# Transformer block: retention heads, forget-gate attention, adaptive modulation, convolutional GEGLU

A Trainium2 kernel in Tile, and a series of changes to it. Each change is traced through the code, then its result is given.

The kernel projects modulated activations for four retention heads and eight forget-gate attention heads, multiplies both by `w_out`, and ends with a gated convolutional feed-forward layer. Most matrix products run on TensorE as sums of high and low F32R parts, while ScalarE and VectorE evacuate PSUM and, with GPSIMD, split operands and normalise. Retention is software-pipelined: `at` files steps under integer times in `todo`, and `emit(t)` writes out the steps of time t in `RANK` order between projection pieces. Scratch tiles come from `sp`, where each tag has a fixed number of slots, and data passes through the DRAM tiles `mixR`, `cum_d` and `gates`. The framework derives the waits between conflicting tile accesses from the order in which the code reads and writes tiles.

## The inputs

The reference program's inputs, by name, type and shape:

~~~text
x: float32 [1, 1024, 1024]
c: float32 [1, 1024]
w_ada: float32 [1, 1024, 6144]
b_ada: float32 [1, 6144]
w_in: float32 [1, 1024, 3592]
b_f: float32 [1, 8]
w_out: float32 [1, 1024, 1024]
ln1_g: float32 [1, 1024]
ln1_b: float32 [1, 1024]
w_up: float32 [1, 1024, 5632]
conv_w: float32 [1, 3, 5632]
conv_b: float32 [1, 5632]
w_down: float32 [1, 2816, 1024]
ln2_g: float32 [1, 1024]
ln2_b: float32 [1, 1024]
~~~

## The kernel

This version passes the check below.

~~~python
from contextlib import ExitStack
import concourse.bass as bass
import concourse.tile as tile
from concourse import mybir
from concourse.masks import make_identity
from concourse._compat import with_exitstack
F32 = mybir.dt.float32
F32R = mybir.dt.float32r
BF16 = mybir.dt.bfloat16
I32 = mybir.dt.int32
AF = mybir.ActivationFunctionType
ALU = mybir.AluOpType
P = 128
S = 1024
D = 1024
NT = S // P
ND = D // P
FH = 8
RH = 4
DFF = 2816
NFF = DFF // P
ALPHA = 2.0 ** 0.25
LN_EPS = 1e-5
GN_EPS = 1e-6
BIG = 1e30
@with_exitstack
def kernel_body(
    ctx: ExitStack,
    tc: tile.TileContext,
    x: bass.AP,
    xT: bass.AP,
    cT: bass.AP,
    ada1: bass.AP,
    ada2: bass.AP,
    b_cols: bass.AP,
    b_rows: bass.AP,
    w_ret: bass.AP,
    w_v: bass.AP,
    b_f: bass.AP,
    w_qk: bass.AP,
    w_out: bass.AP,
    ln1_cols: bass.AP,
    ln_rows: bass.AP,
    w_up: bass.AP,
    conv: bass.AP,
    w_down: bass.AP,
    trig: bass.AP,
    decay: bass.AP,
    rcols: bass.AP,
    out: bass.AP,
):
    nc = tc.nc
    PS = bass.MemoryType.PSUM
    cp = ctx.enter_context(tc.tile_pool(name="cp", bufs=1))
    sp = ctx.enter_context(tc.tile_pool(name="sp", bufs=1))
    dp = ctx.enter_context(tc.tile_pool(name="dp", bufs=1, space=bass.MemoryType.DRAM))
    NB = {"H": 16, "VM": 10, "R": 3, "X": 16, "S": 2, "T": 4}
    def slot(tag, shape, dtype, name):
        return sp.tile(shape, dtype, tag=tag, bufs=NB[tag], name=name)
    def tmp(shape, dtype, name):
        return sp.tile(shape, dtype, tag="T", bufs=4, name=name)
    def small(shape, name):
        return sp.tile(shape, F32, tag="s", bufs=24, name=name)
    def f(ap):
        return ap.bitcast(F32)
    ident = cp.tile([P, P], F32, tag="ident", name="ident")
    make_identity(nc, ident)
    identb = cp.tile([P, P], BF16, tag="identb", name="identb")
    nc.vector.tensor_copy(identb, ident)
    epsc = cp.tile([P, 1], F32, tag="epsc", name="epsc")
    nc.vector.memset(epsc, LN_EPS)
    ones = cp.tile([P, P], F32, tag="ones", name="ones")
    nc.vector.memset(ones, 1.0)
    maskb = cp.tile([P, P], BF16, tag="maskb", name="maskb")
    nc.gpsimd.memset(maskb, 0.0)
    nc.gpsimd.affine_select(
        out=maskb, in_=maskb, pattern=[[-1, P]], compare_op=ALU.is_ge,
        fill=BIG, base=0, channel_multiplier=1,
    )
    tri = cp.tile([P, P], F32, tag="tri", name="tri")
    nc.gpsimd.memset(tri, 1.0)
    nc.gpsimd.affine_select(
        out=tri, in_=tri, pattern=[[1, P]], compare_op=ALU.is_ge,
        fill=0.0, base=0, channel_multiplier=-1,
    )
    cs = cp.tile([P, ND], F32, tag="cs", name="cs")
    nc.sync.dma_start(cs, cT)
    bcol = cp.tile([P, 4, ND], F32, tag="bcol", name="bcol")
    nc.sync.dma_start(bcol, b_cols)
    cse = small([P, ND], "cse")
    nc.scalar.activation(cse, cs, AF.Exp, scale=-1.0)
    nc.vector.tensor_scalar(out=cse, in0=cse, scalar1=1.0, scalar2=None, op0=ALU.add)
    nc.vector.reciprocal(cse, cse)
    nc.vector.tensor_tensor(out=cs, in0=cs, in1=cse, op=ALU.mult)
    for i in (0, 2):
        nc.vector.tensor_scalar(
            out=bcol[:, i, :], in0=bcol[:, i, :], scalar1=1.0, scalar2=None, op0=ALU.add
        )
    mod2 = cp.tile([P, 2, ND], F32, tag="mod2", name="mod2")
    g_row = cp.tile([P, D], F32, tag="g_row", name="g_row")
    def rsqrt(y, t, n, name):
        nc.vector.tensor_scalar(
            out=y.bitcast(I32), in0=t.bitcast(I32), scalar1=-0.5,
            scalar2=float(0x5F3759DF), op0=ALU.mult, op1=ALU.add,
        )
        w = small([P, n], f"w{name}")
        for _ in range(3):
            if n == 1:
                nc.vector.scalar_tensor_tensor(
                    out=w, in0=y, scalar=t, in1=y, op0=ALU.mult, op1=ALU.mult
                )
            else:
                nc.vector.tensor_tensor(out=w, in0=y, in1=y, op=ALU.mult)
                nc.vector.tensor_tensor(out=w, in0=w, in1=t, op=ALU.mult)
            nc.vector.tensor_scalar(
                out=w, in0=w, scalar1=-0.5, scalar2=1.5, op0=ALU.mult, op1=ALU.add
            )
            nc.vector.tensor_tensor(out=y, in0=y, in1=w, op=ALU.mult)
    ps = ctx.enter_context(tc.tile_pool(name="ps", bufs=1, space=PS))
    def bank2(name):
        return ps.tile([P, 1024], F32, tag="A", bufs=2, name=name)
    def bank(name):
        return ps.tile([P, 512], F32, tag="B", bufs=4, name=name)
    def bcast_rows(src, n):
        return bass.AP(tensor=src.tensor, offset=src.offset, ap=[[0, P], [1, n]])
    gates = dp.tile([2, D], F32, tag="gates", name="gates")
    def mod_part(m, k, st):
        if k == 0:
            st["acc"] = slot("VM", [P, D], F32, f"macc{m}")
        acc = st["acc"]
        a = st["a"]
        if k == 0:
            nc.vector.tensor_scalar(
                out=acc, in0=a, scalar1=cs[:, 0:1], scalar2=None, op0=ALU.mult
            )
        else:
            nc.vector.scalar_tensor_tensor(
                out=acc, in0=a, scalar=cs[:, k:k + 1], in1=acc,
                op0=ALU.mult, op1=ALU.add,
            )
    def mod_end(m, acc):
        if m < 2:
            pt = bank(f"mc{m}")
            for j in range(ND):
                nc.tensor.matmul(
                    pt[:, j:j + 1], acc[:, j * P:(j + 1) * P], ones[:, 0:1],
                    start=True, stop=True,
                )
            nc.vector.tensor_tensor(
                out=mod2[:, m, :], in0=pt[:, :ND], in1=bcol[:, 2 + m, :], op=ALU.add
            )
            return
        row = slot("R", [1, D], F32, f"grow{m}")
        nc.sync.dma_start(row, b_rows[m - 2:m - 1, :])
        for n in range(2):
            sl = slice(n * 512, (n + 1) * 512)
            pt = bank(f"mr{m}_{n}")
            nc.tensor.matmul(pt[0:1, :], ones[:, 0:1], acc[:, sl], start=True, stop=True)
            nc.vector.tensor_tensor(
                out=row[:, sl], in0=row[:, sl], in1=pt[0:1, :], op=ALU.add
            )
        nc.sync.dma_start(gates[m - 2:m - 1, :], row)
    hhi, hlo = [], []
    def ret_w(h, j, raw):
        tag = "X" if h % 2 == 0 else "VM"
        w = slot(tag, [P, 2, 512], F32R, f"wr{h}_{j}")
        nc.scalar.copy(w[:, 0, :], raw)
        eng = nc.vector if h == 1 else nc.gpsimd
        eng.tensor_tensor(out=w[:, 1, :], in0=raw, in1=f(w[:, 0, :]), op=ALU.subtract)
        return w
    def three(pt, ahi, alo, whi, wlo, start, stop):
        nc.tensor.matmul(pt, ahi, whi, start=start, stop=False)
        nc.tensor.matmul(pt, ahi, wlo, start=False, stop=False)
        nc.tensor.matmul(pt, alo, whi, start=False, stop=stop)
    blk = tc.block(name='r', schedule_with_timeline_sim=True)
    blk.__enter__()
    fa = [bank2(f"fa{i}") for i in range(2)]
    first = [fa[0][:, :512], fa[0][:, 512:], fa[1][:, :512], fa[1][:, 512:]]
    first += [bank(f"fb{i}") for i in range(3)]
    m1 = bank("m1")
    w0 = []
    mod1 = cp.tile([P, ND, 2], F32, tag="mod1", name="mod1")
    DIRECT = {0: 2, 1: 2}
    def h_slice(j):
        a = [slot("VM", [P, 4, 256], F32, f"ada1_{j}_{k}") for k in range(2)]
        for k in range(2):
            nc.sync.dma_start(a[k], ada1[j, :, 4 * k:4 * k + 4, :])
        xt = slot("VM" if j < 6 else "S", [P, S], F32, f"xt{j}")
        nc.sync.dma_start(xt, xT[j * P:(j + 1) * P, :])
        raw = slot("R", [P, 512], F32, f"wrr0_{j}")
        nc.sync.dma_start(raw, w_ret[0, :, j, :])
        w0.append(ret_w(0, j, raw))
        acc = tmp([P, 256], F32, f"acc1_{j}")
        for k in range(ND - DIRECT.get(j, 0)):
            src = a[k // 4][:, k % 4, :]
            if k == 0:
                nc.vector.tensor_scalar(
                    out=acc, in0=src, scalar1=cs[:, 0:1], scalar2=None, op0=ALU.mult
                )
            else:
                nc.vector.scalar_tensor_tensor(
                    out=acc, in0=src, scalar=cs[:, k:k + 1], in1=acc,
                    op0=ALU.mult, op1=ALU.add,
                )
        return a, acc, xt
    def h_mod(j, a, acc, xt):
        pt = m1[:, 2 * j:2 * j + 2]
        for i in range(2):
            sl = slice(i * P, (i + 1) * P)
            n = DIRECT.get(j, 0)
            for k in range(ND - n, ND):
                nc.tensor.matmul(
                    pt[:, i:i + 1], a[k // 4][:, k % 4, sl], cs[:, k:k + 1],
                    start=(k == ND - n), stop=False,
                )
            nc.tensor.matmul(pt[:, i:i + 1], acc[:, sl], ones[:, 0:1],
                             start=(n == 0), stop=True)
        for i in range(2):
            nc.scalar.activation(
                mod1[:, j, i:i + 1], pt[:, i:i + 1], AF.Identity, bias=bcol[:, i, j:j + 1]
            )
        hi = slot("H", [P, S], F32R, f"hhi{j}")
        lo = slot("H", [P, S], F32R, f"hlo{j}")
        sc, sh = mod1[:, j, 0:1], mod1[:, j, 1:2]
        nc.scalar.activation(hi, xt, AF.Identity, scale=sc, bias=sh)
        nc.scalar.activation(xt, xt, AF.Identity, scale=sc, bias=sh)
        nc.gpsimd.tensor_tensor(out=lo, in0=xt, in1=f(hi), op=ALU.subtract)
        hhi.append(hi)
        hlo.append(lo)
    hs = [h_slice(0), h_slice(1), h_slice(2)]
    h_mod(0, *hs[0])
    h_mod(1, *hs[1])
    for j in range(ND):
        if j + 3 < ND:
            hs.append(h_slice(j + 3))
        hi, lo = hhi[j], hlo[j]
        for c in range(7):
            if c == 3 and j + 2 < ND:
                h_mod(j + 2, *hs[j + 2])
            t = hi[:, c * P:(c + 1) * P]
            nc.tensor.matmul(first[c], t, w0[j][:, 0, :], start=(j == 0), stop=False)
            nc.tensor.matmul(first[c], t, w0[j][:, 1, :], start=False, stop=False)
        for c in range(7):
            nc.tensor.matmul(first[c], lo[:, c * P:(c + 1) * P], w0[j][:, 0, :],
                             start=False, stop=(j == ND - 1))
    tr = slot("S", [P, 2, NT, 64], F32, "trig")
    nc.sync.dma_start(tr, trig)
    dec = slot("S", [P, RH, P], F32, "dec")
    nc.sync.dma_start(dec, decay)
    rc = cp.tile([P, 3, RH], F32, tag="rc", name="rc")
    nc.sync.dma_start(rc, rcols)
    bfb = cp.tile([P, FH], F32, tag="bfb", name="bfb")
    nc.sync.dma_start(bfb, bcast_rows(b_f, FH))
    lnc = cp.tile([P, 2, ND], F32, tag="lnc", name="lnc")
    nc.sync.dma_start(lnc, ln1_cols)
    cw = cp.tile([P, 2 * NFF, 4], F32, tag="cw", name="cw")
    nc.sync.dma_start(cw, conv)
    mixR = dp.tile([RH, P, S], F32, tag="mixR", name="mixR")
    def ret_load(h, j, ws):
        raw = slot("R", [P, 2, 512], F32, f"wrr{h}_{j}")
        nc.sync.dma_start(raw, w_ret[h, :, j:j + 2, :])
        ws.append(ret_w(h, j, raw[:, 0, :]))
        ws.append(ret_w(h, j + 1, raw[:, 1, :]))
    def ret_proj(h, c, ws, part, pt):
        if part == 0:
            pt = bank2(f"rp{h}_{c}")[:, :512]
        for j in range(4 * part, 4 * part + 4):
            three(pt, hhi[j][:, c * P:(c + 1) * P], hlo[j][:, c * P:(c + 1) * P],
                  ws[j][:, 0, :], ws[j][:, 1, :], j == 0, j == ND - 1)
        return pt
    def ret_evac(h, c, pt, st):
        row = st["st"][c // 2][:, c % 2, :]
        nc.scalar.copy(row, pt)
        qk = row[:, 0:256].rearrange("p (a b d) -> p a b d", a=2, b=2)
        cos = tr[:, 0, c, :]
        sb = tr[:, 1, c, :].unsqueeze(1).to_broadcast([P, 2, 64])
        t2 = slot("R", [P, 2, 2, 64], F32, f"rt{h}_{c}")
        nc.gpsimd.tensor_tensor(out=t2[:, :, 0, :], in0=qk[:, :, 1, :], in1=sb, op=ALU.mult)
        nc.gpsimd.tensor_tensor(out=t2[:, :, 1, :], in0=qk[:, :, 0, :], in1=sb, op=ALU.mult)
        nc.vector.tensor_tensor(
            out=qk, in0=qk, in1=cos.unsqueeze(1).unsqueeze(1).to_broadcast([P, 2, 2, 64]),
            op=ALU.mult,
        )
        nc.vector.tensor_tensor(
            out=qk[:, :, 0, :], in0=qk[:, :, 0, :], in1=t2[:, :, 0, :], op=ALU.subtract
        )
        nc.vector.tensor_tensor(
            out=qk[:, :, 1, :], in0=qk[:, :, 1, :], in1=t2[:, :, 1, :], op=ALU.add
        )
    def ret_a(h, c, st):
        row = st["st"][c // 2][:, c % 2, :]
        pq = bank(f"pq{h}_{c}")
        nc.tensor.transpose(pq[:, 0:128], row[:, 0:P], ident)
        nc.tensor.transpose(pq[:, 128:256], row[:, P:2 * P], ident)
        qkT = tmp([P, 256], F32, f"qkT{h}_{c}")
        nc.scalar.copy(qkT, pq[:, 0:256])
        st["qkT", c] = qkT
        if c < NT - 1:
            kz = sp.tile([P, P], F32, tag="kz", bufs=2, name=f"kz{h}_{c}")
            nc.vector.tensor_scalar(
                out=kz, in0=row[:, P:2 * P], scalar1=rc[:, 0, h:h + 1], scalar2=None,
                op0=ALU.mult,
            )
            st["kz"] = kz
    def ret_b(h, c, st):
        row = st["st"][c // 2][:, c % 2, :]
        qkT, v = st["qkT", c], row[:, 2 * P:3 * P]
        pS = bank(f"pS{h}_{c}")
        nc.tensor.matmul(pS[:, 0:128], qkT[:, 128:256], qkT[:, 0:128], start=True, stop=True)
        if c < NT - 1:
            nc.tensor.matmul(pS[:, 128:256], st["kz"], v, start=True, stop=True)
        sT = sp.tile([P, P], F32, tag="sT", bufs=2, name=f"sT{h}_{c}")
        nc.vector.tensor_tensor(out=sT, in0=pS[:, 0:128], in1=dec[:, h, :], op=ALU.mult)
        st["sT"] = sT
        if c < NT - 1:
            R = sp.tile([P, P], F32, tag="Rs", bufs=3, name=f"R{h}_{c}")
            if c == 0:
                nc.vector.tensor_copy(R, pS[:, 128:256])
            else:
                nc.vector.scalar_tensor_tensor(
                    out=R, in0=st["R"][-1], scalar=rc[:, 1, h:h + 1], in1=pS[:, 128:256],
                    op0=ALU.mult, op1=ALU.add,
                )
            st["R"].append(R)
    def ret_c(h, c, st):
        row = st["st"][c // 2][:, c % 2, :]
        q, v = row[:, 0:P], row[:, 2 * P:3 * P]
        po = bank(f"po{h}_{c}")
        nc.tensor.matmul(po[:, 0:128], st["sT"], v, start=True, stop=(c == 0))
        if c > 0:
            nc.tensor.matmul(
                po[:, 0:128], st["qkT", c][:, 0:128], st["R"][c - 1], start=False, stop=True
            )
        bs = small([P, 6], f"bs{h}_{c}")
        nc.vector.bn_stats(out=bs, in_=po[:, 0:128])
        nc.scalar.copy(q, po[:, 0:128])
        nc.vector.bn_aggr(out=st["mv"][:, c, :], in_=bs)
    def ret_swish(h, c, st):
        row = st["st"][c // 2][:, c % 2, :]
        k, g = row[:, P:2 * P], row[:, 3 * P:4 * P]
        nc.scalar.activation(k, g, AF.Tanh, scale=0.5)
        nc.vector.scalar_tensor_tensor(
            out=g, in0=k, scalar=1.0, in1=g, op0=ALU.add, op1=ALU.mult
        )
    def ret_norm(h, st):
        t = small([P, NT], f"gt{h}")
        nc.vector.tensor_scalar(
            out=t, in0=st["mv"][:, :, 1], scalar1=rc[:, 2, h:h + 1], scalar2=None,
            op0=ALU.mult,
        )
        nc.vector.tensor_scalar(
            out=t, in0=t, scalar1=rc[:, 2, h:h + 1], scalar2=GN_EPS,
            op0=ALU.mult, op1=ALU.add,
        )
        r = small([P, NT], f"gr{h}")
        rsqrt(r, t, NT, f"g{h}")
        nc.vector.tensor_scalar(
            out=r, in0=r, scalar1=rc[:, 2, h:h + 1], scalar2=0.5, op0=ALU.mult, op1=ALU.mult
        )
        st["r"] = r
    def ret_gate(h, c, st):
        row = st["st"][c // 2][:, c % 2, :]
        o, g = row[:, 0:P], row[:, 3 * P:4 * P]
        nc.vector.tensor_scalar(
            out=o, in0=o, scalar1=st["mv"][:, c, 0:1], scalar2=st["r"][:, c:c + 1],
            op0=ALU.subtract, op1=ALU.mult,
        )
        nc.gpsimd.tensor_tensor(out=o, in0=o, in1=g, op=ALU.mult)
    def ret_out(h, half, st):
        pt = bank(f"py{h}_{half}")
        for i in range(4):
            c = half * 4 + i
            nc.tensor.transpose(
                pt[:, i * P:(i + 1) * P], st["st"][c // 2][:, c % 2, 0:P], ident
            )
        for q in range(2):
            yt = tmp([P, 256], F32, f"yt{h}_{half}_{q}")
            nc.scalar.copy(yt, pt[:, q * 256:(q + 1) * 256])
            s0 = half * 512 + q * 256
            nc.sync.dma_start(mixR[h, :, s0:s0 + 256], yt)
    wv = []
    def v_load(j):
        raw = slot("R", [P, 2, 520], F32, f"wvr{j}")
        nc.sync.dma_start(raw, w_v[:, j:j + 2, :])
        for i in range(2):
            w = slot("X", [P, 2, 520], F32R, f"wv{j + i}")
            nc.scalar.copy(w[:, 0, :], raw[:, i, :])
            nc.gpsimd.tensor_tensor(
                out=w[:, 1, :], in0=raw[:, i, :], in1=f(w[:, 0, :]), op=ALU.subtract
            )
            wv.append(w)
    sts = []
    def ret_state(h):
        sts.append({
            "st": [slot("X", [P, 2, 512], F32, f"rst{h}_{i}") for i in range(4)],
            "mv": sp.tile([P, NT, 2], F32, tag="mv", bufs=2, name=f"mv{h}"),
            "R": [],
        })
    mst = {}
    A0, N0, O0, O1 = 3, 5, 5, 9
    todo, ends = {}, {}
    def at(t, fn, h, c):
        todo.setdefault(t, []).append((fn, h, c))
    for n in range(RH * NT):
        h, c = divmod(n, NT)
        ta = max(2 * n + A0, 2 * NT - 2 + n)
        late = ta == 2 * n + A0
        tb = ta + 1
        t_c = tb + (2 if late else 1)
        at(t_c, ret_c, h, c)
        ends[h] = t_c
        at(tb, ret_b, h, c)
        at(ta, ret_a, h, c)
        at(t_c + 1, ret_swish, h, c)
    for h in range(RH):
        t = max(2 * NT * (h + 1) + N0, ends[h] + 1)
        at(t, ret_norm, h, None)
        for c in range(NT):
            at(t + 1 + c, ret_gate, h, c)
        at(t + O0, ret_out, h, 0)
        at(t + O1, ret_out, h, 1)
    RANK = (ret_c, ret_b, ret_a, ret_swish, ret_norm, ret_gate, ret_out)
    def emit(t):
        for fn, h, c in sorted(todo.pop(t, []), key=lambda e: RANK.index(e[0])):
            if c is None:
                fn(h, sts[h])
            else:
                fn(h, c, sts[h])
    def mod_load(n):
        m, k = divmod(n, ND)
        if m < 4:
            mst["next"] = slot("R", [P, D], F32, f"ada2_{m}_{k}")
            nc.sync.dma_start(mst["next"], ada2[m, k])
    def mod_piece(n):
        m, k = divmod(n, ND)
        if m < 4:
            mst["a"] = mst["next"]
            mod_load(n + 1)
            mod_part(m, k, mst)
            if k == ND - 1:
                mod_end(m, mst["acc"])
    ret_state(0)
    for c in range(7):
        ret_evac(0, c, first[c], sts[0])
    ws, nws = w0, []
    for j in range(0, ND, 2):
        ret_load(1, j, nws)
    mod_load(0)
    for m in range(NT - 1, RH * NT):
        h, c = divmod(m, NT)
        if c == 0:
            ret_state(h)
            ws, nws = nws, []
        pt = ret_proj(h, c, ws, 0, None)
        emit(2 * m)
        ret_proj(h, c, ws, 1, pt)
        ret_evac(h, c, pt, sts[h])
        emit(2 * m + 1)
        if m >= NT:
            mod_piece(m - NT)
        if h > 0 and 3 <= c < 7:
            if h < RH - 1:
                ret_load(h + 1, 2 * (c - 3), nws)
            else:
                v_load(2 * (c - 3))
    def fox_w(h):
        raw = slot("R", [P, ND, P], F32, f"wqkr{h}")
        nc.sync.dma_start(raw, w_qk[h])
        whi = slot("X", [P, ND, P], F32R, f"wqh{h}")
        wlo = slot("X", [P, ND, P], F32R, f"wql{h}")
        nc.scalar.copy(whi, raw)
        for q in range(2):
            sl = slice(4 * q, 4 * q + 4)
            nc.vector.tensor_tensor(
                out=wlo[:, sl, :], in0=raw[:, sl, :], in1=f(whi[:, sl, :]), op=ALU.subtract
            )
        return whi, wlo
    L = cp.tile([P, NT, FH], F32, tag="L", name="L")
    V2 = [slot("VM", [P, NT, P], F32R, f"V2_{h}") for h in range(FH)]
    cum_d = dp.tile([64, P], F32, tag="cum_d", name="cum_d")
    def v_proj(c, n):
        n0, n1 = (0, 256) if n == 0 else (256, 520)
        pt = bank2(f"vp{c}_{n}") if c % 2 else bank(f"vp{c}_{n}")
        for j in range(ND):
            three(pt[:, :n1 - n0], hhi[j][:, c * P:(c + 1) * P],
                  hlo[j][:, c * P:(c + 1) * P],
                  wv[j][:, 0, n0:n1], wv[j][:, 1, n0:n1], j == 0, j == ND - 1)
        if n == 1:
            nc.vector.tensor_tensor(
                out=L[:, c, :], in0=pt[:, 256:264], in1=bfb, op=ALU.add
            )
        for i in range(4):
            h = 4 * n + i
            a, b = (0, 64) if h % 2 == 0 else (64, 0)
            nc.scalar.copy(V2[h][:, c, a:a + 64], pt[:, i * 64:(i + 1) * 64])
            nc.vector.tensor_tensor(
                out=V2[h][:, c, b:b + 64], in0=pt[:, i * 64:(i + 1) * 64],
                in1=f(V2[h][:, c, a:a + 64]), op=ALU.subtract,
            )
    def lt(name):
        return sp.tile([P, NT, FH], F32, tag="lt", bufs=4, name=name)
    def log_forget():
        e = lt("le")
        nc.scalar.activation(e, L, AF.Abs)
        nc.scalar.activation(e, e, AF.Exp, scale=-1.0)
        z = lt("lz")
        nc.vector.tensor_scalar(out=z, in0=e, scalar1=2.0, scalar2=None, op0=ALU.add)
        nc.vector.reciprocal(z, z)
        nc.vector.tensor_tensor(out=z, in0=z, in1=e, op=ALU.mult)
        z2 = lt("lz2")
        nc.vector.tensor_tensor(out=z2, in0=z, in1=z, op=ALU.mult)
        nc.vector.tensor_scalar(
            out=e, in0=z2, scalar1=1.0 / 17.0, scalar2=1.0 / 15.0, op0=ALU.mult, op1=ALU.add
        )
        for k in (13, 11, 9, 7, 5, 3, 1):
            nc.vector.tensor_tensor(out=e, in0=e, in1=z2, op=ALU.mult)
            nc.vector.tensor_scalar(
                out=e, in0=e, scalar1=1.0 / k, scalar2=None, op0=ALU.add
            )
        nc.vector.scalar_tensor_tensor(
            out=e, in0=e, scalar=2.0, in1=z, op0=ALU.mult, op1=ALU.mult
        )
        nc.vector.tensor_scalar(out=L, in0=L, scalar1=0.0, scalar2=None, op0=ALU.min)
        nc.vector.tensor_tensor(out=L, in0=L, in1=e, op=ALU.subtract)
        Lp = lt("lp")
        nc.vector.memset(Lp[:, 0, :], 0.0)
        for c in range(1, NT):
            nc.vector.tensor_tensor(
                out=Lp[:, c, :], in0=Lp[:, c - 1, :], in1=L[:, c - 1, :], op=ALU.add
            )
        return Lp
    def cum_forget(Lp):
        pc = bank("pcum")
        nc.tensor.matmul(pc[:, :64], tri, L.rearrange("p c h -> p (c h)"),
                         start=True, stop=False)
        nc.tensor.matmul(pc[:, :64], ones, Lp.rearrange("p c h -> p (c h)"),
                         start=False, stop=True)
        cum = lt("cum")
        cumr = cum.rearrange("p c h -> p (c h)").rearrange("p (h c) -> p h c", h=FH)
        nc.vector.tensor_copy(cumr, pc[:, :64].rearrange("p (c h) -> p h c", h=FH))
        return cum
    def cum_store(cum):
        pc = bank("pcumT")
        nc.tensor.transpose(pc[:64, :P], cum.rearrange("p c h -> p (c h)"), ident)
        cumT = tmp([64, P], F32, "cumT")
        nc.vector.tensor_copy(cumT, pc[:64, :P])
        nc.sync.dma_start(cum_d, cumT)
    for q in range(2 * NT):
        n, c = 1 - q // NT, q % NT
        v_proj(c, n)
        emit(2 * RH * NT + q)
        if q % 2 == 0:
            mod_piece(RH * NT - NT + q // 2)
        if q == 3:
            w = fox_w(0)
        if q == 8:
            Lp = log_forget()
        if q == 12:
            cum = cum_forget(Lp)
            nw = fox_w(1)
        if q == 14:
            cum_store(cum)
    blk.__exit__(None, None, None)
    mixF = {}
    def fox_alloc(h):
        t = {n: slot("X", [P, S], F32R, f"{n}{h}") for n in ("qh", "ql", "ks")}
        t["nb"] = slot("X" if h < 2 else "VM", [P, S], F32, f"nb{h}")
        nc.sync.dma_start(t["nb"], bass.AP(
            tensor=cum_d.tensor, offset=cum_d.offset + h * S, ap=[[0, P], [1, S]]))
        return t
    def fox_proj(h, w, T, t, part):
        whi, wlo = w
        qh, ql, ks = T["qh"], T["ql"], T["ks"]
        sl = slice(t * 512, (t + 1) * 512)
        if part == 0:
            T["pt"] = bank(f"qk{h}_{t}")
        pt = T["pt"]
        for j in (2 * part, 2 * part + 1):
            nc.tensor.matmul(pt, whi[:, j, :], hhi[j][:, sl], start=(j == 0), stop=False)
            nc.tensor.matmul(pt, whi[:, j, :], hlo[j][:, sl], start=False, stop=False)
            nc.tensor.matmul(
                pt, wlo[:, j, :], hhi[j][:, sl], start=False, stop=(j == ND - 1)
            )
        if part == 3:
            nc.scalar.activation(qh[:64, sl], pt[:64], AF.Copy, scale=-0.125)
            nc.scalar.copy(ks[:64, sl], pt[64:])
            nc.vector.scalar_tensor_tensor(
                out=ql[:64, sl], in0=pt[:64], scalar=-0.125, in1=f(qh[:64, sl]),
                op0=ALU.mult, op1=ALU.subtract,
            )
            nc.vector.tensor_tensor(
                out=ks[64:, sl], in0=pt[64:], in1=f(ks[:64, sl]), op=ALU.subtract
            )
            nc.scalar.copy(qh[64:, sl], f(qh[:64, sl]))
            nc.vector.tensor_copy(ql[64:, sl], f(ql[:64, sl]))
    def fox_scores(h, i, T):
        qh, ql, ks, nb = T["qh"], T["ql"], T["ks"], T["nb"]
        span = (i + 1) * P
        tag = "S" if i % 2 == 0 else "R" if h < FH - 1 else "VM"
        Ssb = slot(tag, [P, S], F32, f"S{h}_{i}")
        cuts = [(0, min(max(span, 256), 512))]
        if span > 512:
            cuts.append((512, max(span, 768)))
        mn = small([P, 1], f"mn{h}_{i}")
        qs = slice(i * P, (i + 1) * P)
        pt = bank2(f"ps{h}_{i}")
        for k0, k1 in cuts:
            last = k0 <= i * P < k1
            nc.tensor.matmul(pt[:, k0:k1], qh[:, qs], ks[:, k0:k1], start=True, stop=False)
            nc.tensor.matmul(pt[:, k0:k1], ql[:, qs], ks[:, k0:k1],
                             start=False, stop=not last)
            if last:
                nc.tensor.matmul(pt[:, i * P:(i + 1) * P], identb, maskb,
                                 start=False, stop=True)
        nc.vector.tensor_tensor_reduce(
            out=Ssb[:, :span], in0=pt[:, :span], in1=nb[:, :span], scale=1.0, scalar=3e38,
            op0=ALU.add, op1=ALU.min, accum_out=mn,
        )
        den = small([P, 1], f"dn{h}_{i}")
        nc.scalar.activation(
            Ssb[:, :span], Ssb[:, :span], AF.Exp, scale=-1.0, bias=mn, accum_out=den,
        )
        nc.vector.reciprocal(den, den)
        nc.gpsimd.tensor_tensor(
            out=Ssb[:, :span], in0=Ssb[:, :span], in1=den.to_broadcast([P, span]),
            op=ALU.mult,
        )
        return Ssb
    PT = {}
    def fox_turn(h, i, Ssb):
        g, qo = divmod(i, 2)
        nkb = 2 * g + 2
        if qo == 0:
            PT[h, g] = [[slot("X", [P, 4, 256], F32R, f"pt{h}_{g}_{t}_{u}") for u in range(2)]
                        for t in range((nkb + 3) // 4)]
            for u in range(2):
                nc.vector.memset(
                    f(PT[h, g][(nkb - 1) // 4][u][:, (nkb - 1) % 4, 0:128]), 0.0)
        for t in range((i + 4) // 4):
            kbs = range(4 * t, min(4 * t + 4, i + 1))
            n = len(kbs)
            pt = bank(f"pt{h}_{i}_{t}")
            for kb in kbs:
                nc.tensor.transpose(
                    pt[:, (kb % 4) * P:(kb % 4 + 1) * P], Ssb[:, kb * P:(kb + 1) * P], ident
                )
            src = pt[:, :n * P].rearrange("p (k q) -> p k q", q=P)
            dh = PT[h, g][t][0][:, :n, qo * P:(qo + 1) * P]
            dl = PT[h, g][t][1][:, :n, qo * P:(qo + 1) * P]
            nc.scalar.copy(dh, src)
            nc.vector.tensor_tensor(out=dl, in0=src, in1=f(dh), op=ALU.subtract)
    def fox_pv(h, g):
        odd = h % 2
        nkb = 2 * g + 2
        pts = PT.pop((h, g))
        pv = bank(f"pv{h}_{g}")
        for kb in range(nkb):
            for u in range(2):
                nc.tensor.matmul(
                    pv[:, :256], V2[h][:, kb, :], pts[kb // 4][u][:, kb % 4, :],
                    start=(kb == 0 and u == 0), stop=(kb == nkb - 1 and u == 1),
                )
        a, b = (0, 64) if not odd else (64, 0)
        dst = mixF[h // 4, g // 2][a:a + 64, (h // 2) % 2, (g % 2) * 256:(g % 2) * 256 + 256]
        nc.scalar.copy(dst, pv[b:b + 64, :256])
        nc.vector.tensor_tensor(out=dst, in0=pv[a:a + 64, :256], in1=dst, op=ALU.add)
    AB = cp.tile([P, 2, ND], F32, tag="AB", name="AB")
    nc.vector.tensor_tensor(out=AB, in0=lnc, in1=mod2[:, 0:1, :].to_broadcast([P, 2, ND]),
                            op=ALU.mult)
    nc.vector.tensor_tensor(out=AB[:, 1, :], in0=AB[:, 1, :], in1=mod2[:, 1, :], op=ALU.add)
    def ln_stats(acc, nm):
        bs = small([P, 2, 6], f"lbs{nm}")
        for n in range(2):
            nc.vector.bn_stats(out=bs[:, n, :], in_=acc[:, n * 512:(n + 1) * 512])
        mv = small([P, 2], f"lmv{nm}")
        nc.vector.bn_aggr(out=mv, in_=bs)
        r = small([P, 1], f"lr{nm}")
        nc.scalar.activation(r, mv[:, 1:2], AF.Sqrt, bias=epsc)
        nc.vector.reciprocal(r, r)
        return mv[:, 0:1], r
    def layer_norm_(acc, nm):
        mu, r = ln_stats(acc, nm)
        nb_ = small([P, 1], f"lnb{nm}")
        nc.vector.scalar_tensor_tensor(
            out=nb_, in0=mu, scalar=-1.0, in1=r, op0=ALU.mult, op1=ALU.mult
        )
        nc.scalar.activation(acc, acc, AF.Identity, scale=r, bias=nb_)
    accs = []
    h2 = {}
    lrow = {}
    def residual(i):
        if i % 4 == 0:
            for k in range(2):
                lrow[k] = slot("X" if i == 0 else "H", [P, D], F32, f"lrow{k}_{i}")
                nc.sync.dma_start(lrow[k], bcast_rows(ln_rows[k], D))
                nc.scalar.activation(lrow[k], lrow[k], AF.Copy, scale=ALPHA)
        nc.gpsimd.tensor_tensor(out=accs[i], in0=accs[i], in1=lrow[0], op=ALU.mult)
        nc.gpsimd.tensor_tensor(out=accs[i], in0=accs[i], in1=lrow[1], op=ALU.add)
    def h2_tiles(i):
        half, q0 = i // 4, (i % 4) * P
        acc = accs[i]
        if i % 4 == 0:
            for jp in range(4):
                for u in range(2):
                    h2[jp, half, u] = slot("X", [P, 2, 512], F32R, f"h2_{jp}_{half}_{u}")
        for q in range(2):
            pt = bank(f"nT{i}_{q}")
            for b in range(4):
                j = 4 * q + b
                nc.tensor.transpose(pt[:, b * P:(b + 1) * P], acc[:, j * P:(j + 1) * P], ident)
            for jp in range(2 * q, 2 * q + 2):
                t_ = tmp([P, 2, P], F32, f"hf{i}_{jp}")
                for b in range(2):
                    j = 2 * jp + b
                    nc.scalar.activation(
                        t_[:, b, :], pt[:, (j % 4) * P:(j % 4 + 1) * P], AF.Identity,
                        scale=AB[:, 0, j:j + 1], bias=AB[:, 1, j:j + 1],
                    )
                dh = h2[jp, half, 0][:, :, q0:q0 + P]
                nc.vector.tensor_copy(dh, t_)
                nc.vector.tensor_tensor(
                    out=h2[jp, half, 1][:, :, q0:q0 + P], in0=t_, in1=f(dh), op=ALU.subtract
                )
    wo, wraw = {}, {}
    def wo_load(m):
        wraw[m] = slot("X", [P, D], F32, f"wor{m}")
        nc.sync.dma_start(wraw[m], w_out[m * P:(m + 1) * P, :])
    def wo_split(m):
        raw = wraw[m]
        hi = slot("H", [P, D], F32R, f"woh{m}")
        lo = slot("H", [P, D], F32R, f"wol{m}")
        nc.scalar.copy(hi, raw)
        eng = nc.gpsimd if m in (1, 2, 3, 5) else nc.vector
        eng.tensor_tensor(out=lo, in0=raw, in1=f(hi), op=ALU.subtract)
        wo[m] = (hi, lo)
    sos, mxs, ops = {}, {}, {}
    def x_load(i):
        acc = slot("VM", [P, D], F32, f"acc{i}")
        nc.sync.dma_start(acc, x[i * P:(i + 1) * P, :])
        accs.append(acc)
    def op_load(i):
        so = slot("X" if i < 2 else "S", [P, S], F32, f"so{i}")
        sos[i] = so
        nc.sync.dma_start(
            so[:, 0:512].rearrange("p (h s) -> p h s", h=RH),
            mixR[:, :, i * P:(i + 1) * P].rearrange("h d s -> d h s"),
        )
    def op_split(i, m4):
        half, q0 = i // 4, (i % 4) * P
        s_ = slot("R", [P, 2, 4, P], F32R, f"mxs{i}_{m4}")
        for k in range(2):
            if m4 == 0:
                src = mixF[k, half][:, :, q0:q0 + P]
            else:
                src = sos[i][:, 256 * k:256 * k + 256].rearrange("p (h s) -> p h s", h=2)
            nc.scalar.copy(s_[:, 0, 2 * k:2 * k + 2, :], src)
            nc.vector.tensor_tensor(
                out=s_[:, 1, 2 * k:2 * k + 2, :], in0=src,
                in1=f(s_[:, 0, 2 * k:2 * k + 2, :]), op=ALU.subtract,
            )
        mxs[i, m4] = s_
    def op_mm(i, m4):
        if m4 == 1:
            ops[i] = bank2(f"op{i}")
        s_ = mxs[i, m4]
        for n in range(2):
            sl = slice(n * 512, (n + 1) * 512)
            for m in range(4 * m4, 4 * m4 + 4):
                three(ops[i][:, sl], s_[:, 0, m % 4, :], s_[:, 1, m % 4, :],
                      wo[m][0][:, sl], wo[m][1][:, sl], m == 4, m == 3)
    def op_end(i):
        acc, t_ = accs[i], sos[i][:, 512:1024]
        for n in range(2):
            sl = slice(n * 512, (n + 1) * 512)
            nc.vector.tensor_tensor(out=t_, in0=ops[i][:, sl], in1=g_row[:, sl], op=ALU.mult)
            nc.vector.scalar_tensor_tensor(
                out=acc[:, sl], in0=acc[:, sl], scalar=ALPHA, in1=t_,
                op0=ALU.mult, op1=ALU.add,
            )
        layer_norm_(acc, f"a{i}")
    LAG = 3
    LOADS = {1: (4,), 2: (5, 6), 3: (7,), 4: (0,), 5: (1,), 6: (2,), 7: (3,)}
    SPLITS = {5: (4,), 6: (5,), 7: (6, 7), 8: (0, 1), 9: (2, 3)}
    T = {0: fox_alloc(0)}
    for part in range(4):
        fox_proj(0, w, T[0], 0, part)
    fox_proj(0, w, T[0], 1, 0)
    Sb = {}
    def proj(h, i):
        if i < 3:
            fox_proj(h, w, T[h], 1, i + 1)
        elif h + 1 < FH:
            fox_proj(h + 1, w, T[h + 1], *divmod(i - 3, 4))
    for s_ in range(FH * NT + LAG + 1):
        h, i = divmod(s_, NT)
        if h < FH:
            if i == 0:
                if h % 4 == 0:
                    for half in range(2):
                        mixF[h // 4, half] = slot("VM", [P, 2, 512], F32, f"mixF{h // 4}_{half}")
            if i == 3:
                w = nw
                if h + 1 < FH:
                    T[h + 1] = fox_alloc(h + 1)
            if i >= 3:
                proj(h, i)
            Sb[s_] = fox_scores(h, i, T[h])
            if i == 4 and h + 2 < FH:
                nw = fox_w(h + 2)
        r = s_ - LAG - 1
        if r >= 0 and r % 2 == 1:
            fox_pv(r // NT, (r % NT) // 2)
        r = s_ - LAG
        if 0 <= r < FH * NT:
            fox_turn(r // NT, r % NT, Sb.pop(r))
        if h < FH and not (i >= 3):
            proj(h, i)
        if h == FH - 1 and i == 0:
            for q in range(2):
                op_load(q)
                op_split(q, 1)
            nc.sync.dma_start(g_row, bcast_rows(gates[0], D))
        if h == FH - 1:
            for m in LOADS.get(i, ()):
                wo_load(m)
            for m in SPLITS.get(i, ()):
                wo_split(m)
        if s_ == FH * NT:
            for m in SPLITS[8]:
                wo_split(m)
            for q in range(2):
                x_load(q)
            op_mm(0, 1)
        if s_ == FH * NT + 1:
            op_mm(1, 1)
            for m in SPLITS[9]:
                wo_split(m)
            op_split(0, 0)
    for i in range(NT):
        op_mm(i, 0)
        if i + 1 < NT:
            op_split(i + 1, 0)
        if i + 2 < NT:
            x_load(i + 2)
            op_load(i + 2)
            op_split(i + 2, 1)
        op_end(i)
        if 1 <= i < NT - 1:
            op_mm(i + 1, 1)
        if i > 0:
            h2_tiles(i - 1)
            if i - 1 < 4:
                residual(i - 1)
    def up_w(m, tag="R"):
        raw = slot(tag, [P, ND, P], F32, f"wur{m}")
        nc.sync.dma_start(raw, w_up[m])
        hi = slot("H", [P, ND, P], F32R, f"wuh{m}")
        lo = slot("H", [P, ND, P], F32R, f"wul{m}")
        nc.scalar.copy(hi, raw)
        nc.vector.tensor_tensor(out=lo, in0=raw, in1=f(hi), op=ALU.subtract)
        return hi, lo
    def up_half(m, w, pt, t):
        whi, wlo = w
        o = pt[:, t * 512:(t + 1) * 512]
        for j in range(ND):
            hh = h2[j // 2, t, 0][:, j % 2, :]
            hl = h2[j // 2, t, 1][:, j % 2, :]
            nc.tensor.matmul(o, whi[:, j, :], hh, start=(j == 0), stop=False)
            nc.tensor.matmul(o, whi[:, j, :], hl, start=False, stop=False)
            nc.tensor.matmul(o, wlo[:, j, :], hh, start=False, stop=(j == ND - 1))
    def conv3(m, pt):
        y = slot("VM" if m < NFF else "S", [P, S], F32, f"y{m}")
        nc.scalar.activation(y, pt, AF.Identity, scale=cw[:, m, 2:3], bias=cw[:, m, 3:4])
        nc.vector.scalar_tensor_tensor(
            out=y[:, 1:], in0=pt[:, :S - 1], scalar=cw[:, m, 1:2], in1=y[:, 1:],
            op0=ALU.mult, op1=ALU.add,
        )
        nc.vector.scalar_tensor_tensor(
            out=y[:, 2:], in0=pt[:, :S - 2], scalar=cw[:, m, 0:1], in1=y[:, 2:],
            op0=ALU.mult, op1=ALU.add,
        )
        return y
    def up(ff):
        ys = []
        for u in range(2):
            m = u * NFF + ff
            pt = bank2(f"up{m}")
            for t in range(2):
                up_half(m, uw[ff][u], pt, t)
            ys.append(conv3(m, pt))
        return ys
    def geglu(ff, ya, yb):
        nc.scalar.activation(ya, ya, AF.Gelu)
        nc.vector.tensor_tensor(out=ya, in0=ya, in1=yb, op=ALU.mult)
        gh = slot("H", [P, S], F32R, f"gh{ff}")
        gl = slot("H", [P, S], F32R, f"gl{ff}")
        nc.scalar.copy(gh, ya)
        nc.vector.tensor_tensor(out=gl, in0=ya, in1=f(gh), op=ALU.subtract)
        gs[ff] = (gh, gl)
    def down_w(ff):
        tag = "X" if ff >= NFF - 3 else "H"
        raw = slot("R", [P, D], F32, f"wdr{ff}")
        nc.sync.dma_start(raw, w_down[ff * P:(ff + 1) * P, :])
        nc.gpsimd.tensor_tensor(out=raw, in0=raw, in1=g_row, op=ALU.mult)
        hi = slot(tag, [P, D], F32R, f"wdh{ff}")
        lo = slot(tag, [P, D], F32R, f"wdl{ff}")
        nc.scalar.copy(hi, raw)
        nc.vector.tensor_tensor(out=lo, in0=raw, in1=f(hi), op=ALU.subtract)
        wd[ff] = (hi, lo)
    def down_tile(i, ffs, sums=None):
        for n in range(2):
            sl = slice(n * 512, (n + 1) * 512)
            pt = bank(f"dn{i}_{n}_{ffs[0]}")
            for q, ff in enumerate(ffs):
                gh, gl = gs[ff]
                three(pt, gh[:, i * P:(i + 1) * P], gl[:, i * P:(i + 1) * P],
                      wd[ff][0][:, sl], wd[ff][1][:, sl], q == 0, q == len(ffs) - 1)
            if sums is None:
                nc.vector.tensor_tensor(
                    out=accs[i][:, sl], in0=accs[i][:, sl], in1=pt, op=ALU.add
                )
            else:
                nc.vector.tensor_tensor_reduce(
                    out=accs[i][:, sl], in0=accs[i][:, sl], in1=pt, scale=1.0,
                    scalar=(0.0 if n == 0 else sums[:, 0:1]), op0=ALU.add, op1=ALU.add,
                    accum_out=sums[:, n:n + 1],
                )
    def finish1(i):
        nmu = small([P, 1], f"fm{i}")
        nc.vector.tensor_scalar(
            out=nmu, in0=fin[i][:, 1:2], scalar1=-1.0 / D, scalar2=None, op0=ALU.mult
        )
        sq = slot("S", [P, D], F32, f"fsq{i}")
        ss = small([P, 1], f"fs{i}")
        nc.scalar.activation(sq, accs[i], AF.Square, bias=nmu, accum_out=ss)
        nc.scalar.activation(ss, ss, AF.Sqrt, scale=1.0 / D, bias=epsc)
        nc.vector.scalar_tensor_tensor(
            out=accs[i], in0=accs[i], scalar=nmu, in1=fr[0], op0=ALU.add, op1=ALU.mult
        )
        fin[i] = ss
    def finish2(i):
        r = fin[i]
        nc.vector.reciprocal(r, r)
        for n in range(2):
            sl = slice(n * 512, (n + 1) * 512)
            eng = nc.vector
            eng.scalar_tensor_tensor(
                out=accs[i][:, sl], in0=accs[i][:, sl], scalar=r, in1=fr[1][:, sl],
                op0=ALU.mult, op1=ALU.add,
            )
            if i == NT - 1:
                nc.sync.dma_start(out[i * P:(i + 1) * P, sl], accs[i][:, sl])
        if i < NT - 1:
            nc.sync.dma_start(out[i * P:(i + 1) * P, :], accs[i])
    gs, wd, fr = {}, {}, []
    uw = {0: (up_w(0), up_w(NFF, "S"))}
    p0 = [bank2(f"up{m}") for m in (0, NFF)]
    for u in range(2):
        up_half(u * NFF, uw[0][u], p0[u], 0)
    h2_tiles(NT - 1)
    nc.sync.dma_start(g_row, bcast_rows(gates[1], D))
    for u in range(2):
        up_half(u * NFF, uw[0][u], p0[u], 1)
    y0 = [conv3(u * NFF, p0[u]) for u in range(2)]
    def up_w2(ff):
        if ff < NFF:
            uw[ff] = (up_w(ff), up_w(NFF + ff))
    up_w2(1)
    geglu(0, *y0)
    for i in range(4, NT):
        residual(i)
    down_w(0)
    def up_step(ff):
        ys = up(ff)
        up_w2(ff + 1)
        geglu(ff, *ys)
    chunks = [[0]] + [[a, a + 1] for a in range(1, NFF - 3, 2)] + [[NFF - 3, NFF - 2, NFF - 1]]
    for ci, ffs in enumerate(chunks[:-1]):
        nxt = chunks[ci + 1]
        for ff in ffs[1:]:
            up_step(ff)
        up_step(nxt[0])
        if len(nxt) == 3:
            up_step(nxt[1])
            up_step(nxt[2])
        for i in range(NT):
            down_tile(i, ffs)
        for ff in nxt:
            down_w(ff)
    for k in range(2):
        r_ = slot("H", [P, D], F32, f"frow{k}")
        nc.sync.dma_start(r_, bcast_rows(ln_rows[2 + k], D))
        fr.append(r_)
    fin = {}
    for i in range(NT + 1):
        if i < NT:
            fin[i] = small([P, 2], f"fsum{i}")
            down_tile(i, chunks[-1], fin[i])
        if i > 0:
            finish2(i - 1)
        if i < NT:
            finish1(i)
def _tables():
    import numpy as np
    f32 = np.float32
    pos = np.arange(S, dtype=f32)
    inv = np.power(f32(10000.0), -np.arange(0, P, 2, dtype=f32) / f32(P)).astype(f32)
    ang = pos[:, None] * inv[None, :]
    t = np.stack([np.cos(ang), np.sin(ang)]).astype(f32)
    trig = t.reshape(2, NT, P, 64).transpose(2, 0, 1, 3)
    h = np.arange(RH, dtype=np.float64)
    lg = np.log1p(-np.exp2(-5.0 - h))
    i = np.arange(P, dtype=np.float64)
    sc = P ** -0.5
    m = np.exp(-(i[:, None] + 1.0) * lg[None, :]) * sc
    dec = np.where(i[:, None, None] <= i[None, None, :], m[:, :, None], 0.0)
    zeta = np.exp((P - 1.0 - i)[:, None] * lg[None, :]) * sc
    gch = np.broadcast_to(np.exp(P * lg)[None, :], (P, RH))
    xi = np.exp((i + 1.0)[:, None] * lg[None, :])
    rc = np.stack([zeta, gch, xi], axis=1)
    return trig.astype(f32), dec.astype(f32), rc.astype(f32)
def kernel(**inputs):
    import numpy as np
    import concourse.bacc as _bacc
    from concourse.bass_utils import run_bass_kernel_spmd as _run
    a = {k: np.asarray(v) for k, v in inputs.items()}
    x = a["x"][0]
    w_ada = a["w_ada"][0].reshape(ND, P, 6, D)
    b_ada = a["b_ada"][0].reshape(6, D)
    w_in = a["w_in"][0]
    cols = b_ada.reshape(6, ND, P).transpose(2, 0, 1)
    trig, dec, rc = _tables()
    sc_sh = w_ada[:, :, [1, 0], :].reshape(ND, P, 2, ND, P)
    qk = np.stack([w_in[:, 0:512].reshape(D, FH, 64), w_in[:, 512:1024].reshape(D, FH, 64)], axis=2)
    r4 = np.stack([w_in[:, 1544 + 512 * k:2056 + 512 * k].reshape(D, RH, P) for k in range(4)], axis=2)
    arrs = {
        "x": x,
        "xT": x.T,
        "cT": a["c"][0].reshape(ND, P).T,
        "ada1": sc_sh.transpose(3, 1, 0, 2, 4).reshape(ND, P, ND, 256),
        "ada2": w_ada[:, :, [4, 3, 2, 5], :].transpose(2, 0, 1, 3),
        "b_cols": cols[:, [1, 0, 4, 3], :],
        "b_rows": b_ada[[2, 5]],
        "w_ret": r4.reshape(ND, P, RH, 512).transpose(2, 1, 0, 3),
        "w_v": w_in[:, 1024:1544].reshape(ND, P, 520).transpose(1, 0, 2),
        "b_f": a["b_f"][0],
        "w_qk": qk.reshape(ND, P, FH, P).transpose(2, 1, 0, 3),
        "w_out": a["w_out"][0],
        "ln1_cols": np.stack([a["ln1_g"][0], a["ln1_b"][0]]).reshape(2, ND, P).transpose(2, 0, 1),
        "ln_rows": np.stack([a["ln1_g"][0], a["ln1_b"][0], a["ln2_g"][0], a["ln2_b"][0]]),
        "w_up": a["w_up"][0].reshape(ND, P, 2 * NFF, P).transpose(2, 1, 0, 3),
        "conv": np.concatenate([a["conv_w"][0], a["conv_b"]]).reshape(4, 2 * NFF, P).transpose(2, 1, 0),
        "w_down": a["w_down"][0],
        "trig": trig,
        "decay": dec,
        "rcols": rc,
    }
    nc = _bacc.Bacc("TRN2", target_bir_lowering=False, num_devices=1)
    arrays, args = {}, []
    for name, v in arrs.items():
        v = np.ascontiguousarray(v)
        arrays[f"in_{name}_dram"] = v
        args.append(nc.dram_tensor(f"in_{name}_dram", v.shape, mybir.dt.from_np(v.dtype), kind="ExternalInput").ap())
    args.append(nc.dram_tensor("out_0_dram", (S, D), F32, kind="ExternalOutput").ap())
    with tile.TileContext(nc) as tc:
        kernel_body(tc, *args)
    r = _run(nc, [arrays], core_ids=[0])
    return r.results[0]["out_0_dram"].reshape(1, S, D)
~~~

## The check

Each version is built for the chip and then run in the instruction-level simulator with its race detector on. The run must end, and the outputs must be finite and agree with the reference within bounds. A version can fail by a data race (a PSUM bank conflict among them), a semaphore race, a deadlock, NaN or inf, wrong values, a read of memory that it has not written, or a refusal by the build. The simulator fills memory that was never written with NaN and refuses most reads of bytes that still belong to an earlier tile. Tile gives a tile its slot at its first write; tiles of one tag take their slots in the order in which the code first writes them, while other ready work may be reordered; a deadlock over slots is found when the kernel is built.

## Change 1, to the kernel above

~~~diff
--- before.py
+++ after.py
@@ -413,7 +413,7 @@
         at(ta, ret_a, h, c)
         at(t_c + 1, ret_swish, h, c)
     for h in range(RH):
-        t = max(2 * NT * (h + 1) + N0, ends[h] + 1)
+        t = 2 * NT * (h + 1) + N0
         at(t, ret_norm, h, None)
         for c in range(NT):
             at(t + 1 + c, ret_gate, h, c)
~~~

The start time of `ret_norm`, `ret_gate` and `ret_out` for each head becomes `2 * NT * (h + 1) + N0` alone, without the lower bound `ends[h] + 1`. Two things are to be checked: whether every `ret_c` of a head is emitted before the `ret_norm` that reads all of `st["mv"]`, and whether each chunk's `ret_swish` still precedes the `ret_gate` that reads `g`.

For head 0, `ta = max(2 * n + A0, 2 * NT - 2 + n)` is 14 + n, and `t_c` is 16 + n. `ret_c` therefore falls at 21 for chunk 5, at 22 for chunk 6 and at 23 for chunk 7. The new line gives `ret_norm` the time 16 + 5 = 21.

`RANK` puts `ret_c` first inside `emit(21)`, so chunks 0 to 5 have issued `nc.vector.bn_aggr(out=st["mv"][:, c, :], in_=bs)`. The first instruction of `ret_norm` takes `in0=st["mv"][:, :, 1]`, which spans all eight chunks. Waits follow code order, so the writes of chunks 6 and 7 are placed behind this read. Two of the eight columns of head 0's `mv` tile are read before anything fills them.

Head 0's `ret_swish` falls at 17 + c and its `ret_gate` at 22 + c, so `g` is ready for each gate. For heads 1 to 3, `ends[h] + 1` is 37, 53 and 69, equal to the new times. The break is head 0's read of unwritten statistics.

Verdict: it reads memory that it has not written, or goes out of bounds.

Result: the version read memory that it had not written, or went out of bounds.

~~~text
RuntimeError: Attempt to read data for sbuf tensor mv0_528 (id: 92) accessed memory that's partially uninitialized
~~~

## Change 2, to the kernel above

~~~diff
--- before.py
+++ after.py
@@ -274,7 +274,7 @@
         qk = row[:, 0:256].rearrange("p (a b d) -> p a b d", a=2, b=2)
         cos = tr[:, 0, c, :]
         sb = tr[:, 1, c, :].unsqueeze(1).to_broadcast([P, 2, 64])
-        t2 = slot("R", [P, 2, 2, 64], F32, f"rt{h}_{c}")
+        t2 = tmp([P, 2, 2, 64], F32, f"rt{h}_{c}")
         nc.gpsimd.tensor_tensor(out=t2[:, :, 0, :], in0=qk[:, :, 1, :], in1=sb, op=ALU.mult)
         nc.gpsimd.tensor_tensor(out=t2[:, :, 1, :], in0=qk[:, :, 0, :], in1=sb, op=ALU.mult)
         nc.vector.tensor_tensor(
@@ -338,10 +338,10 @@
     def ret_swish(h, c, st):
         row = st["st"][c // 2][:, c % 2, :]
         k, g = row[:, P:2 * P], row[:, 3 * P:4 * P]
-        nc.scalar.activation(k, g, AF.Tanh, scale=0.5)
-        nc.vector.scalar_tensor_tensor(
-            out=g, in0=k, scalar=1.0, in1=g, op0=ALU.add, op1=ALU.mult
-        )
+        nc.scalar.activation(k, g, AF.Exp, scale=-1.0)
+        nc.vector.tensor_scalar(out=k, in0=k, scalar1=1.0, scalar2=None, op0=ALU.add)
+        nc.vector.reciprocal(k, k)
+        nc.vector.tensor_tensor(out=g, in0=g, in1=k, op=ALU.mult)
     def ret_norm(h, st):
         t = small([P, NT], f"gt{h}")
         nc.vector.tensor_scalar(
@@ -355,7 +355,7 @@
         r = small([P, NT], f"gr{h}")
         rsqrt(r, t, NT, f"g{h}")
         nc.vector.tensor_scalar(
-            out=r, in0=r, scalar1=rc[:, 2, h:h + 1], scalar2=0.5, op0=ALU.mult, op1=ALU.mult
+            out=r, in0=r, scalar1=rc[:, 2, h:h + 1], scalar2=None, op0=ALU.mult
         )
         st["r"] = r
     def ret_gate(h, c, st):
@@ -463,6 +463,7 @@
                 ret_load(h + 1, 2 * (c - 3), nws)
             else:
                 v_load(2 * (c - 3))
+    blk.__exit__(None, None, None)
     def fox_w(h):
         raw = slot("R", [P, ND, P], F32, f"wqkr{h}")
         nc.sync.dma_start(raw, w_qk[h])
@@ -553,14 +554,13 @@
             mod_piece(RH * NT - NT + q // 2)
         if q == 3:
             w = fox_w(0)
-        if q == 8:
+        if q == 9:
             Lp = log_forget()
-        if q == 12:
+        if q == 11:
             cum = cum_forget(Lp)
             nw = fox_w(1)
-        if q == 14:
+        if q == 12:
             cum_store(cum)
-    blk.__exit__(None, None, None)
     mixF = {}
     def fox_alloc(h):
         t = {n: slot("X", [P, S], F32R, f"{n}{h}") for n in ("qh", "ql", "ks")}
~~~

The change moves `t2` to tag `T`, computes the swish with `Exp` and a reciprocal, drops the 0.5 in `ret_norm`, closes `blk` before the V projection and shifts the forget-gate steps. Two things are to be checked: whether tag `T` always frees a slot for `t2` while `qkT` tiles await `ret_c`, and whether `L` is complete when `log_forget` reads it at `q == 9`.

`ret_a` and `ret_c` stand at 14 + n and 16 + n up to n = 10, and at 2n + 3 and 2n + 6 from n = 11. `RANK` emits `ret_c` before `ret_a`, so at most two `qkT` tiles are ever waiting. `t2` is written and last read inside `ret_evac`, and `yt` inside `ret_out`. Two of the four slots of `T` therefore depend on no later code, and `t2` holds 256 fp32 values per partition like `qkT`.

`n, c = 1 - q // NT, q % NT` makes `n == 1` for `q` 0 to 7, and each such `v_proj` writes `L[:, c, :]` for c = `q`. All eight chunks precede `q == 9`, and `Lp` and `cum` are made before `q` 11 and 12 use them. `sp` and `ps` are opened through `ctx.enter_context`, not by `blk`, so tiles live at its new exit keep their slots.

The swish now leaves factor 1 in `g`, and `r` carries no 0.5, so the product is 1. At `q == 11`, tag `X` holds eight `wv`, two tiles of `fox_w(0)` and `rst3_2`, `rst3_3`: 12 of 16, so `fox_w(1)` fits.

Verdict: it passes the check.

Result: the version passed the check.

## Change 3, on top of change 2

~~~diff
--- before.py
+++ after.py
@@ -397,7 +397,7 @@
             "R": [],
         })
     mst = {}
-    A0, N0, O0, O1 = 3, 5, 5, 9
+    A0, N0, O0, O1 = 3, 5, 7, 11
     todo, ends = {}, {}
     def at(t, fn, h, c):
         todo.setdefault(t, []).append((fn, h, c))
~~~

The offsets `O0` and `O1`, which place the two `ret_out` calls of each head after its `ret_norm`, go from 5 and 9 to 7 and 11. Two things are to be checked: whether each head's `rst` tiles are released before later tiles of tag `X` need their slots, and whether every `ret_out` entry in `todo` falls on a time that some `emit` call reaches.

Tag `X` has 16 slots. `rst2_0` is first written by `ret_evac` at m = 16, after `emit(32)`. `ret_out` of head 0 now falls at 31 and 35, so `rst0_0` and `rst0_1` are free while two `rst0`, four `rst1` and eight `wr2` tiles hold 14. `rst3_0` follows `emit(48)`, which holds head 1's second `ret_out`, and `fox_w(0)` at `q == 3` follows head 2's at 64. At `q == 11`, eight `wv`, two tiles of `fox_w(0)` and at most four `rst3` hold at most 14, and `fox_w(1)` needs two. Slots suffice.

For head 3, `ends[3]` is 68, so t = max(69, 69) = 69. Its `ret_out` entries go under 76 and 80. The main loop calls `emit` for 14 to 63, and `emit(2 * RH * NT + q)` with `q` 0 to 15 covers 64 to 79. The key 80 stays in `todo`.

That entry is `ret_out(3, 1)`, the writer of `mixR[3, :, 512:1024]`. `op_load(4)` reads `mixR[:, :, i * P:(i + 1) * P]` over all four heads, and head 3's part there was never written. The DRAM tile still holds the NaN fill in those columns.

Verdict: it produces NaN or inf.

Result: the version produced NaN or inf.

~~~text
NonfiniteError: mixR_523 has 16384 nan elements, 25%
~~~

## Change 4, to the kernel above

~~~diff
--- before.py
+++ after.py
@@ -463,6 +463,7 @@
                 ret_load(h + 1, 2 * (c - 3), nws)
             else:
                 v_load(2 * (c - 3))
+    blk.__exit__(None, None, None)
     def fox_w(h):
         raw = slot("R", [P, ND, P], F32, f"wqkr{h}")
         nc.sync.dma_start(raw, w_qk[h])
@@ -553,14 +554,13 @@
             mod_piece(RH * NT - NT + q // 2)
         if q == 3:
             w = fox_w(0)
-        if q == 8:
+        if q == 9:
             Lp = log_forget()
-        if q == 12:
+        if q == 11:
             cum = cum_forget(Lp)
             nw = fox_w(1)
-        if q == 14:
+        if q == 12:
             cum_store(cum)
-    blk.__exit__(None, None, None)
     mixF = {}
     def fox_alloc(h):
         t = {n: slot("X", [P, S], F32R, f"{n}{h}") for n in ("qh", "ql", "ks")}
~~~

The block `r` now closes before the V projection, and `log_forget`, `cum_forget` with `fox_w(1)`, and `cum_store` run at `q` 9, 11 and 12. Two things are to be checked: whether tag `X` can give `fox_w(1)` its slots at `q == 11`, and whether tiles still live at the new `blk.__exit__`, such as `mst["next"]`, keep their slots until their last readers.

At `q == 11` tag `X` holds the eight `wv` tiles, read until `q` 15, and `wqh0`, `wql0` from `q == 3`. Head 2's `ret_out` calls fall at 58 and 62, inside the main loop. Head 3's fall at 74 and 78, so `emit(74)` at `q` 10 has covered `rst3_0` and `rst3_1`, leaving two `rst3` tiles. That is 12 of 16 slots, and the two of `fox_w(1)` make 14.

`sp` is opened through `ctx.enter_context`, not by `blk`, and a slot passes on after every accessor of its tile. At m = 31 `mod_piece(23)` loads `ada2_3_0`, and `mod_piece(24)` at `q` 0 reads it. At `q` 11 tag `R` holds `ada2_3_6` and `wqkr1`, two of three.

`v_proj` writes `L` while `n == 1`, which is `q` 0 to 7. `log_forget` at 9 therefore sees eight chunks, and `Lp` then `cum` exist when 11 and 12 read them. `cum_d` is stored before `fox_alloc(0)` reads it.

Verdict: it passes the check.

Result: the version passed the check.

## Change 5, to the kernel above

~~~diff
--- before.py
+++ after.py
@@ -338,10 +338,10 @@
     def ret_swish(h, c, st):
         row = st["st"][c // 2][:, c % 2, :]
         k, g = row[:, P:2 * P], row[:, 3 * P:4 * P]
-        nc.scalar.activation(k, g, AF.Tanh, scale=0.5)
-        nc.vector.scalar_tensor_tensor(
-            out=g, in0=k, scalar=1.0, in1=g, op0=ALU.add, op1=ALU.mult
-        )
+        nc.scalar.activation(k, g, AF.Exp, scale=-1.0)
+        nc.vector.tensor_scalar(out=k, in0=k, scalar1=1.0, scalar2=None, op0=ALU.add)
+        nc.vector.reciprocal(k, k)
+        nc.vector.tensor_tensor(out=g, in0=g, in1=k, op=ALU.mult)
     def ret_norm(h, st):
         t = small([P, NT], f"gt{h}")
         nc.vector.tensor_scalar(
~~~

`ret_swish` now forms the gate as `g` times the reciprocal of one plus `Exp` of `-g`, in place of the `Tanh` form; `ret_norm` is unchanged. Two things are to be checked: whether nothing needs the old contents of `k` once `ret_swish` overwrites them, and whether the constant factor left in `g` and the one `ret_norm` puts into `r` multiply to one.

`k` is `row[:, P:2 * P]`. Its readers after the rotation in `ret_evac` are the second transpose of `ret_a` and the `kz` multiply there, both emitted at `ta`. `ret_swish` is emitted at `t_c + 1`, three or four steps later, and `ret_b` uses `qkT` and `kz` instead. Overwriting `k` harms nothing.

The ScalarE page of the Trainium skill, "ScalarE: Activation LUTs", gives an activation as func(scale * in + bias), so `k` becomes exp(-g). The next three lines leave g / (1 + exp(-g)) in `g`, the full swish with factor 1. The replaced form, g(1 + tanh(g/2)), equals twice the swish. `ret_norm` still prints `scalar2=0.5`, so `r` carries one half, and `ret_gate` multiplies `o` by `r` and by `g`. The factors give 0.5.

Every retention output in `mixR` is therefore half its value. `op_mm` adds it, through rows 512 to 1023 of `w_out`, to an unscaled attention part, and `op_end` adds `ALPHA` times x. `layer_norm_` cannot remove a factor on one term, so finite but wrong values reach `out`.

Verdict: it gives wrong values.

Result: the version gave wrong values.

~~~text
output 0 (1, 1024, 1024): relative error 1.015e-01 (under 2e-2 is asked for); farthest at (0, 234, 403): 3.2804861068725586 for 10.36789321899414
~~~

## Change 6, to the kernel above

~~~diff
--- before.py
+++ after.py
@@ -274,7 +274,7 @@
         qk = row[:, 0:256].rearrange("p (a b d) -> p a b d", a=2, b=2)
         cos = tr[:, 0, c, :]
         sb = tr[:, 1, c, :].unsqueeze(1).to_broadcast([P, 2, 64])
-        t2 = slot("R", [P, 2, 2, 64], F32, f"rt{h}_{c}")
+        t2 = tmp([P, 2, 2, 64], F32, f"rt{h}_{c}")
         nc.gpsimd.tensor_tensor(out=t2[:, :, 0, :], in0=qk[:, :, 1, :], in1=sb, op=ALU.mult)
         nc.gpsimd.tensor_tensor(out=t2[:, :, 1, :], in0=qk[:, :, 0, :], in1=sb, op=ALU.mult)
         nc.vector.tensor_tensor(
~~~

The rotary temporary `t2` in `ret_evac` is taken from tag `T` with four slots, through `tmp`, in place of tag `R` with three. Two things are to be checked: whether the first writes of `t2`, `qkT` and `yt` in tag `T` can always proceed while earlier `qkT` tiles await `ret_c`, and whether the shape of `t2` fits the slot size of tag `T`.

`qkT` is written in `ret_a` at `ta` and last read no later than `ret_c` at `t_c`. Up to n = 10 these are 14 + n and 16 + n; from n = 11 they are 2n + 3 and 2n + 6, with a new chunk every two steps. `RANK` places `ret_c` ahead of `ret_a`, so after any `emit` at most two `qkT` tiles wait. The seven `ret_evac` calls on `first` come before any `emit`, when `h_mod` has already read every `acc1` tile.

`t2` gets its two GPSIMD writes and two VectorE reads inside one `ret_evac`. Each `yt` is copied and sent to `mixR` inside one `ret_out`. With two of four slots held by `qkT`, the other two return through code already written, so no first write in `T` waits on a later `ret_c`.

`t2` is `[P, 2, 2, 64]` in fp32: 256 values, 1024 bytes per partition. `qkT` and `yt` are `[P, 256]`, the same size. The rotary arithmetic and its engines are untouched, and tag `R` serves one kind of tile fewer.

Verdict: it passes the check.

Result: the version passed the check.
